# A change to a kernel

A Trainium2 kernel in Tile for eight cores. Each change is traced through the code before it is run; then its result is given, and at the end why.

## The reference

~~~python
import jax, jax.numpy as jnp
from jax import lax
import numpy as np
D_MODEL = 1024
BATCH = 1
SEQ = 2048
DEPTH = 1
POOL_WINDOWS = (2, 4, 8, 16)
POOL_GROUPS = len(POOL_WINDOWS)
POOL_GROUP_DIM = D_MODEL // 8
POOL_WIDTH = POOL_GROUPS * POOL_GROUP_DIM
HGRN_HEAD_DIM = 128
HGRN_HEADS = D_MODEL // HGRN_HEAD_DIM
HGRN_WIDTH = HGRN_HEADS * HGRN_HEAD_DIM
CHUNK = 64
NORM_EPS = 1e-6
IN_SIZES = (POOL_WIDTH, POOL_WIDTH, HGRN_WIDTH, HGRN_WIDTH, HGRN_WIDTH, HGRN_WIDTH, D_MODEL, D_MODEL)
IN_WIDTH = sum(IN_SIZES)
kernel_name = "hybrid_pool_hgrn2_gated_block"
def rms_norm(x, g):
    xf = x.astype(jnp.float32)
    y = xf * lax.rsqrt(jnp.mean(xf * xf, axis=-1, keepdims=True) + NORM_EPS)
    return (y * g.astype(jnp.float32)).astype(x.dtype)
def multiscale_pool(u):
    b, s, _ = u.shape
    uf = u.astype(jnp.float32)
    csum = lax.cumsum(uf, axis=1)
    pos = jnp.arange(s, dtype=jnp.float32) + 1.0
    outs = []
    for gi, w in enumerate(POOL_WINDOWS):
        sl = slice(gi * POOL_GROUP_DIM, (gi + 1) * POOL_GROUP_DIM)
        cg = csum[:, :, sl]
        prev = jnp.pad(cg, ((0, 0), (w, 0), (0, 0)))[:, :s]
        count = jnp.minimum(pos, float(w))[None, :, None]
        outs.append((cg - prev) / count - uf[:, :, sl])
    return jnp.stack(outs, axis=2)
def _hgrn2_chunk_step(state, inp):
    q, k, v, logf = inp
    cum = jnp.cumsum(logf, axis=2)
    o_inter = jnp.einsum('bhtk,bhkv->bhtv', q * jnp.exp(cum), state)
    c = q.shape[2]
    causal = jnp.tril(jnp.ones((c, c), dtype=bool))[:, :, None]
    diff = cum[:, :, :, None, :] - cum[:, :, None, :, :]
    decay = jnp.where(causal, jnp.exp(jnp.minimum(diff, 0.0)), 0.0)
    scores = jnp.sum(q[:, :, :, None, :] * k[:, :, None, :, :] * decay, axis=-1)
    o = o_inter + jnp.einsum('bhts,bhsv->bhtv', scores, v)
    last = cum[:, :, -1:, :]
    new_state = (jnp.exp(last[:, :, 0, :])[..., None] * state
                 + jnp.einsum('bhsk,bhsv->bhkv', k * jnp.exp(last - cum), v))
    return new_state, o
def hgrn2(q, k, v, logf):
    b, s, h, dk = q.shape
    n = s // CHUNK
    def to_chunks(t):
        return t.reshape(b, n, CHUNK, h, t.shape[-1]).transpose(1, 0, 3, 2, 4)
    state0 = jnp.zeros((b, h, dk, v.shape[-1]), jnp.float32)
    _, o = lax.scan(_hgrn2_chunk_step, state0,
                    (to_chunks(q), to_chunks(k), to_chunks(v), to_chunks(logf)))
    return o.transpose(1, 0, 3, 2, 4).reshape(b, s, h, v.shape[-1])
def setup_float32(seed: int = 0) -> dict:
    key = jax.random.key(0)
    ks = jax.random.split(key, 16)
    L, D = DEPTH, D_MODEL
    nrm = jax.random.normal
    return {
        "x": nrm(ks[0], (BATCH, SEQ, D), jnp.float32),
        "c": nrm(ks[1], (BATCH, D), jnp.float32),
        "w_ada": nrm(ks[2], (L, D, 3 * D), jnp.float32) * (0.5 * D ** -0.5),
        "b_ada": nrm(ks[3], (L, 3 * D), jnp.float32) * 0.02,
        "g_pre": 1.0 + 0.02 * nrm(ks[4], (L, D), jnp.float32),
        "g_post": 1.0 + 0.02 * nrm(ks[5], (L, D), jnp.float32),
        "w_in": nrm(ks[6], (L, D, IN_WIDTH), jnp.float32) * D ** -0.5,
        "pool_w": nrm(ks[7], (L, POOL_GROUPS, POOL_GROUP_DIM, POOL_GROUP_DIM), jnp.float32) * POOL_GROUP_DIM ** -0.5,
        "pool_scale": 1.0 + 0.02 * nrm(ks[8], (L, POOL_WIDTH), jnp.float32),
        "lb_logits": nrm(ks[9], (L, HGRN_WIDTH), jnp.float32),
        "hgrn_norm_g": 1.0 + 0.02 * nrm(ks[10], (L, HGRN_HEAD_DIM), jnp.float32),
        "w_pool_o": nrm(ks[11], (L, POOL_WIDTH, D), jnp.float32) * POOL_WIDTH ** -0.5,
        "w_hgrn_o": nrm(ks[12], (L, HGRN_WIDTH, D), jnp.float32) * HGRN_WIDTH ** -0.5,
        "w_out": nrm(ks[13], (L, D, D), jnp.float32) * D ** -0.5,
    }
def reference_float32(x, c, w_ada, b_ada, g_pre, g_post, w_in, pool_w, pool_scale, lb_logits,
              hgrn_norm_g, w_pool_o, w_hgrn_o, w_out):
    b, s, d = x.shape
    p = jax.nn.softmax(lb_logits.astype(jnp.float32), axis=0)
    lower_bounds = jnp.cumsum(p, axis=0) - p[0:1]
    split_idx = np.cumsum(IN_SIZES)[:-1].tolist()
    c_act = jax.nn.silu(c)
    for l in range(DEPTH):
        ada = c_act @ w_ada[l] + b_ada[l]
        shift, scale, gate = jnp.split(ada[:, None, :], 3, axis=-1)
        h = rms_norm(x, g_pre[l]) * (1.0 + scale) + shift
        (pv, pg, hq, hf, hi, hg, mg_pool, mg_hgrn) = jnp.split(h @ w_in[l], split_idx, axis=-1)
        pooled = multiscale_pool(pv)
        pooled = jnp.einsum('bsgc,gcd->bsgd', pooled, pool_w[l].astype(jnp.float32))
        pooled = pooled.reshape(b, s, POOL_WIDTH) * pool_scale[l]
        branch_a = (pooled.astype(x.dtype) * jax.nn.silu(pg)) @ w_pool_o[l]
        shp = (b, s, HGRN_HEADS, HGRN_HEAD_DIM)
        lb = jnp.clip(lower_bounds[l], 0.0, 1.0).reshape(HGRN_HEADS, HGRN_HEAD_DIM)
        zf = hf.astype(jnp.float32).reshape(shp)
        f = lb + (1.0 - lb) * jax.nn.sigmoid(zf)
        logf = jnp.log(jnp.maximum(f, 1e-30))
        k = 1.0 - f
        q = jax.nn.silu(hq.astype(jnp.float32)).reshape(shp)
        v = hi.astype(jnp.float32).reshape(shp)
        o = hgrn2(q, k, v, logf)
        o = rms_norm(o, hgrn_norm_g[l]).astype(x.dtype).reshape(b, s, HGRN_WIDTH)
        branch_b = (o * jax.nn.silu(hg)) @ w_hgrn_o[l]
        merged = jax.nn.sigmoid(mg_pool) * branch_a + jax.nn.sigmoid(mg_hgrn) * branch_b
        y = merged @ w_out[l]
        x = x + gate * rms_norm(y, g_post[l])
    return x
_drawn_inputs = setup_float32
def setup_float32(seed=0):
    import zlib
    import numpy as np
    out = dict(_drawn_inputs(seed))
    spreads = {}
    factors = {'g_pre': 6.838, 'g_post': 22.411, 'pool_scale': 26.62, 'hgrn_norm_g': 64.0}
    for name, (base, spread) in spreads.items():
        noise = np.random.default_rng([zlib.crc32(name.encode()), seed]).standard_normal(out[name].shape)
        drawn = base * np.exp(spread * noise) if base else spread * noise
        out[name] = __import__('jax').numpy.asarray(drawn.astype(out[name].dtype))
    for name, factor in factors.items():
        out[name] = (out[name] * factor).astype(out[name].dtype)
    return out
def setup_inputs():
    return {k: jnp.asarray(v).astype(jnp.bfloat16) for k, v in setup_float32(0).items()}
def reference(**inputs):
    out = reference_float32(**{k: v.astype(jnp.float32) for k, v in inputs.items()})
    return jax.tree.map(lambda v: v.astype(jnp.bfloat16), out)
~~~

## The kernel

This version passes the check below.

~~~python
import ml_dtypes
import numpy as np
import concourse.bass as bass
from concourse import mybir
from concourse.libnrt import PhysicalAddress, get_dma_mask_from_physical, logical_to_physical_core_id
BF = mybir.dt.bfloat16
F32 = mybir.dt.float32
U8 = mybir.dt.uint8
ACT = mybir.ActivationFunctionType
OP = mybir.AluOpType
NCORE = 8
D = 1024
KT = 8
P = 128
HALF = 1024
HALO = 16
EPS = 1e-6
WINDOWS = (2, 4, 8, 16)
MASKED = (1, 2, 4, 8)
def input_shard_spec():
    m = ("core_a", "core_b", "hbm")
    return {"w_ada": (None, m, None), "c": (None, m)}
def _level_masks():
    out = np.zeros((P, len(MASKED), 8, 64), np.uint8)
    s = np.arange(P)[:, None]
    r = np.arange(64)[None, :]
    for i, b in enumerate(MASKED):
        t = (r // b) * 2 * b + b + r % b
        m = (s // (2 * b) == t // (2 * b)) & (s % (2 * b) < b)
        out[:, i, :, :] = m[:, None, :]
    return out.reshape(P, -1)
def _same_token(m, dtype):
    i = np.arange(P)
    return (i[:, None] % m == i[None, :] % m).astype(dtype)
def _core_table():
    tab = np.zeros((NCORE, 4 * HALO + 2), np.float32)
    for r in range(NCORE):
        pos = r * P + np.arange(HALO) + 1.0
        for g, w in enumerate(WINDOWS):
            tab[r, g * HALO : (g + 1) * HALO] = 1.0 / np.minimum(pos, w)
        tab[r, 64] = 0.0 if r == 0 else 1.0
        tab[r, 65] = 1.0
    return tab
def kernel(tc, ins, outs):
    nc = tc.nc
    V, S, G, T = nc.vector, nc.scalar, nc.gpsimd, nc.tensor
    out = outs[0]
    ident_d = nc.inline_tensor(np.eye(P, dtype=np.float32).astype(ml_dtypes.bfloat16), name="ident_bf")
    mask_d = nc.inline_tensor(_level_masks(), name="lvl_masks")
    pair_d = nc.inline_tensor(_same_token(64, ml_dtypes.bfloat16), name="same_token")
    quad_d = nc.inline_tensor(_same_token(32, np.float32), name="same_token4")
    tab_d = nc.inline_tensor(_core_table(), name="core_tab")
    pid = nc.sync.partition_id()
    import contextlib
    with contextlib.ExitStack() as es:
        cst = es.enter_context(tc.sbuf_pool(name="cst", bufs=1))
        wp = es.enter_context(tc.sbuf_pool(name="wp", bufs=1))
        hp = es.enter_context(tc.sbuf_pool(name="hp", bufs=1))
        wk = es.enter_context(tc.sbuf_pool(name="wk", bufs=2))
        pmm = es.enter_context(tc.psum_pool(name="pmm", bufs=3))
        ptr = es.enter_context(tc.psum_pool(name="ptr", bufs=2))
        psc = es.enter_context(tc.psum_pool(name="psc", bufs=2))
        po = es.enter_context(tc.psum_pool(name="po", bufs=1))
        hand = {mybir.EngineType.PE, mybir.EngineType.SP, mybir.EngineType.Activation}
        start = contextlib.ExitStack()
        start.enter_context(tc.manual_schedule(engines=hand | {mybir.EngineType.Pool, mybir.EngineType.DVE}))
        x = ins["x"]
        w_in = ins["w_in"]
        xo = cst.tile([P, 2, D], BF, name="xo")
        xh = cst.tile([2 * HALO, D], BF, name="xh")
        crow = cst.tile([1, P], BF, name="crow")
        rows = cst.tile([48, P], BF, name="rows")
        ident = cst.tile([P, P], BF, name="ident")
        masks = cst.tile([P, 4, 512], U8, name="masks")
        tab = cst.tile([P, 66], F32, name="tab")
        mhalf = cst.tile([P, 8], F32, name="mhalf")
        epsb = cst.tile([P, 1], F32, name="epsb")
        pair = cst.tile([P, P], BF, name="pair")
        quad = cst.tile([P, P], F32, name="quad")
        gp4 = cst.tile([P, 256], BF, name="gp4")
        gp2 = cst.tile([P, 512], BF, name="gp2")
        wada = wp.tile([P, 3 * D], BF, name="wada", tag="w8", bufs=6)
        wh = wp.tile([P, KT, 4, P], BF, name="wh")
        wmg = [wp.tile([P, KT, 512], BF, name=f"wmg{i}", tag="w8", bufs=6) for i in range(4)]
        wpv = wp.tile([P, KT, 512], BF, name="wpv", tag="w8", bufs=6)
        wpg = wp.tile([P, KT, 512], BF, name="wpg", tag="w8", bufs=6)
        poolw = wp.tile([P, 4, P], BF, name="poolw")
        wpo = wp.tile([P, 4, D], BF, name="wpo", tag="w8", bufs=6)
        hall = [hp.tile([P, NCORE, KT, P], BF, name=f"hall{h}", tag="h16", bufs=2) for h in range(2)]
        dma = nc.sync.dma_start
        gdma = nc.gpsimd.dma_start
        def after(inst, on):
            tc.add_manual_dep(
                inst.ins,
                on.ins.name,
                mybir.DependencyInfo(mybir.DependencyClass.Sync, mybir.DependencyReason.DATA),
                reason="load order",
            )
            return inst
        def wcols(lo, n):
            return w_in[0, :, lo : lo + n].rearrange("(k p) n -> p k n", p=P)
        def load_wh(j, lo=0, hi=KT):
            src = w_in[0, lo * P : hi * P, bass.ds(pid * P + 1024 * (j + 1), P)]
            return dma(out=wh[:, lo:hi, j, :], in_=src.rearrange("(k p) n -> p k n", p=P))
        nc.scalar.dma_start(out=ident[:], in_=ident_d[:, :])
        dma(out=crow[:], in_=ins["c"][:, :])
        for i in range(2):
            dma(out=wada[:, i * D : (i + 1) * D], in_=ins["w_ada"][0, :, i * D : (i + 1) * D])
        dma(out=xo[:, 0, :], in_=x[0, bass.ds(pid * P, P), :])
        dma(out=xo[:, 1, :], in_=x[0, bass.ds(pid * P + HALF, P), :])
        dma(out=xh[0:HALO, :], in_=x[0, bass.ds((pid * P + 2 * HALF - HALO) % (2 * HALF), HALO), :])
        dma(out=xh[HALO:, :], in_=x[0, bass.ds(pid * P + HALF - HALO, HALO), :])
        load_wh(1, 0, 4)
        G.memset(mhalf[:], -0.5)
        G.memset(epsb[:], EPS)
        gdma(out=rows[0:8, :], in_=ins["g_pre"].rearrange("a (k p) -> (a k) p", p=P))
        gdma(out=rows[8:16, :], in_=ins["g_post"].rearrange("a (k p) -> (a k) p", p=P))
        gdma(out=rows[16:20, :], in_=ins["pool_scale"].rearrange("a (k p) -> (a k) p", p=P))
        gdma(out=rows[20:21, :], in_=ins["hgrn_norm_g"][:, :])
        gdma(out=rows[21:45, :], in_=ins["b_ada"].rearrange("a (k p) -> (a k) p", p=P))
        ada_own = [cst.tile([P, n], F32, name=f"ada_own{n}") for n in (16, 8)]
        adab = cst.tile([P, NCORE + 1, 16], F32, name="adab")
        adac = [adab[:, 0:NCORE, :], cst.tile([P, NCORE, 8], F32, name="adac8")[:]]
        hts2 = hp.tile([P, 2, KT, P], BF, name="hts2")
        hts = [hts2[:, h] for h in range(2)]
        hpl = hp.tile([P, KT, 2 * P + 2 * HALO], BF, name="hpl")
        hth = hpl[:, :, 2 * P :]
        og = [hp.tile([P, NCORE, P], BF, name=f"og{h}") for h in range(2)]
        ogr = [hp.tile([P, NCORE, P], BF, name=f"ogr{h}") for h in range(2)]
        ces = contextlib.ExitStack()
        coll = ces.enter_context(
            tc.collective(
                replica_groups=[list(range(NCORE))],
                shared_outs=[adac[0], adac[1], hall[0][:], hall[1][:], ogr[0][:], ogr[1][:]],
                sems=8,
            )
        )
        sem = coll.sems
        srcs = [xo[:, 0, :], xo[:, 1, :], xh[:]]
        ss = cst.tile([P, 4], F32, name="ss")
        rs = cst.tile([P, 3], F32, name="rs")
        xp = {}
        ON_ACT = (2, 3, 5, 7)
        def square(i):
            n = P if i < 2 else 2 * HALO
            sq = wk.tile([P, D], BF, name="sq", tag="tmp", bufs=4)
            if i == 0:
                S.activation(sq[:, 0:512], srcs[0][:, 0:512], ACT.Square, scale=1.0 / 32, accum_out=ss[:, 0:1])
                V.tensor_tensor_reduce(
                    sq[:, 512:], srcs[0][:, 512:], srcs[0][:, 512:], 1.0 / D, EPS, OP.mult, OP.add, accum_out=ss[:, 3:4]
                )
                return
            S.activation(sq[0:n, :], srcs[i], ACT.Square, scale=1.0 / 32, accum_out=ss[0:n, i : i + 1])
        def rstd(i):
            if i < 2:
                S.activation(rs[:, i : i + 1], ss[:, i : i + 1], ACT.Sqrt, bias=epsb[:] if i else ss[:, 3:4])
                return
            V.tensor_scalar_add(rs[:, i : i + 1], ss[:, i : i + 1], EPS)
            G.tensor_tensor(rs[:, i : i + 1], rs[:, i : i + 1], mhalf[:, 0:1], OP.pow)
        def normed(i):
            n = P if i < 2 else 2 * HALO
            xn = wk.tile([P, D], BF, name="xn", tag="tmp", bufs=4)
            pools = (ptr, ptr, pmm, pmm) if i == 0 else (psc, psc) if i == 1 else (ptr, ptr)
            tags = {id(ptr): "tr", id(pmm): "mm", id(psc): "sc"}
            ts = [pl.tile([P, 4, n], BF, name="xp", tag=tags[id(pl)]) for pl in pools]
            for a in range(2):
                V.tensor_scalar(xn[0:n, a * 512 : a * 512 + 512], srcs[i][0:n, a * 512 : a * 512 + 512], rs[0:n, i : i + 1], None, OP.mult)
                for k in ((0, 1, 2, 3), (4, 6, 5, 7))[a]:
                    on_act = k in ON_ACT
                    xp[i, k] = ts[on_act + (2 * a if i == 0 else 0)][:, 2 * a + (k % 2 if a == 0 else (k - 4) // 2), :]
                    T.transpose(xp[i, k], xn[0:n, k * P : (k + 1) * P], ident[0:n, 0:n])
        def modulate(i, ks):
            dst = hts[i] if i < 2 else hth
            for k in ks:
                src = xp[i, k]
                if k in ON_ACT:
                    S.activation(dst[:, k, :], src, ACT.Identity, bias=sh[:, k : k + 1], scale=am[:, k : k + 1])
                else:
                    V.tensor_scalar(dst[:, k, :], src, am[:, k : k + 1], sh[:, k : k + 1], OP.mult, OP.add)
        def spread(h, part, sg_):
            inc = coll.remote_dma_broadcast_einops(hall[h][:, :, part, :], hts[h][:, part, :], remote_sem=sg_, repeat="R p k f -> S p R k f")
            coll.wait_inc(sg_, inc, acquire=[hall[h][:, :, part, :]])
        wz = gp2
        G.memset(wz[:], 0.0)
        wt = po.tile([P, 512], F32, name="wt", tag="o")
        def spin(n, m=512):
            for _ in range(n):
                T.matmul(wt[:, 0:m], wz[:, 0:P], wz[:, 0:m], start=True, stop=True)
        V.memset(ss[:], 1.0)
        ccp = ptr.tile([P, 2], BF, name="ccp", tag="tr")
        T.transpose(ccp[:, 0:1], crow[:], ident[0:1, 0:1])
        ccol = cst.tile([P, 1], F32, name="ccol")
        V.tensor_copy(ccol[:], ccp[:, 0:1])
        csig = cst.tile([P, 1], F32, name="csig")
        S.activation(csig[:], ccol[:], ACT.Sigmoid)
        warmup = cst.tile([P, 2], BF, name="warmup")
        S.activation(warmup[:, 0:1], csig[:], ACT.Sqrt)
        cact = cst.tile([P, 1], BF, name="cact")
        V.tensor_mul(cact[:], ccol[:], csig[:])
        adap = psc.tile([P, 24], F32, name="adap", tag="sc")
        def ada_part(i, adap):
            lo, n = ((0, 16), (16, 8))[i]
            for j in range(lo, lo + n):
                T.matmul(adap[:, j : j + 1], wada[:, j * P : (j + 1) * P], cact[:], start=True, stop=True)
            return V.tensor_copy(ada_own[i][:], adap[:, lo : lo + n])
        def ada_share(i):
            inc = coll.remote_dma_broadcast_einops(adac[i], ada_own[i][:], remote_sem=sem[(0, 7)[i]], repeat="R p j -> S p R j")
            coll.wait_inc(sem[(0, 7)[i]], inc, acquire=[adac[i]])
        ada_done = ada_part(0, adap)
        spin(2)
        ada_share(0)
        square(0)
        rstd(0)
        square(1)
        rstd(1)
        for i in range(2):
            after(dma(out=wmg[0][:, :, i * 256 : (i + 1) * 256], in_=wcols(5120 + 256 * i, 256)), ada_done)
        load_wh(1, 4, 8)
        colp = pmm.tile([P, 48], BF, name="colp", tag="mm")
        T.transpose(colp[:, 0:45], rows[0:45, :], ident[0:45, 0:45])
        cols = cst.tile([P, 48], F32, name="cols")
        V.tensor_copy(cols[:, 0:45], colp[:, 0:45])
        V.tensor_copy(adab[:, 8, 0:8], colp[:, 21:29])
        V.tensor_scalar_add(adab[:, 8, 8:16], colp[:, 29:37], 1.0)
        spin(3)
        V.reciprocal(rs[:, 0:1], rs[:, 0:1])
        normed(0)
        adaf = cst.tile([P, 24], F32, name="adaf")
        V.tensor_reduce(adaf[:, 0:16], adab[:].rearrange("p r j -> p j r"), op=OP.add, axis=mybir.AxisListType.X)
        sh = adaf
        am = cst.tile([P, 8], F32, name="am")
        V.tensor_mul(am[:], adaf[:, 8:16], cols[:, 0:8])
        V.reciprocal(rs[:, 1:2], rs[:, 1:2])
        modulate(0, range(0, 4))
        spread(0, slice(0, 4), sem[1])
        modulate(0, range(4, 6))
        spread(0, slice(4, 6), sem[5])
        modulate(0, range(6, 8))
        spread(0, slice(6, 8), sem[6])
        S.activation(warmup[:, 1:2], am[:, 0:1], ACT.Sigmoid)
        mark = cst.tile([P, 1], BF, name="mark")
        begun = V.tensor_copy(mark[:], hts[0][:, 7, 0:1])
        after(load_wh(0), begun)
        load_wh(2)
        load_wh(3)
        dma(out=wada[:, 2 * D :], in_=ins["w_ada"][0, :, 2 * D :])
        gates = hp.tile([P, 16, 2, P], BF, name="gates")
        halves = {}
        READY = (0, 2, 1, 3, 4, 5, 6, 7)
        def gate_half(h, pair_):
            if pair_ == 0:
                halves[h] = [
                    pmm.tile([P, 2, P], F32, name="mg", tag="mm"),
                    (pmm if h else po).tile([P, 2, P], F32, name="mg", tag="mm" if h else "o"),
                ]
            for k in READY:
                for i in range(2):
                    m = 2 * pair_ + i
                    T.matmul(halves[h][i][:, pair_, :], wmg[0][:, k, m * P : (m + 1) * P], hts[h][:, k, :], start=k == 0, stop=k == KT - 1)
            if pair_ == 1:
                for i in range(2):
                    S.activation(gates[:, i:4:2, h, :], halves[h][i][:], ACT.Sigmoid)
        def gate_group(i, j):
            mg = pmm.tile([P, 2, 2, P], F32, name="mg", tag="mm")
            for m in range(2):
                for k in range(KT):
                    T.matmul(mg[:, m], wmg[i][:, k, (2 * j + m) * P : (2 * j + m + 1) * P], hts2[:, :, k, :], start=k == 0, stop=k == KT - 1)
            lo = 4 * i + 2 * j
            S.activation(gates[:, lo : lo + 2], mg[:], ACT.Sigmoid)
        gate_half(0, 0)
        normed(1)
        modulate(1, range(8))
        square(2)
        gate_half(0, 1)
        gate_half(1, 0)
        gate_half(1, 1)
        rstd(2)
        normed(2)
        modulate(2, range(8))
        dma(out=masks[:], in_=mask_d[:, :].rearrange("p (l n) -> p l n", l=4))
        dma(out=tab[:], in_=tab_d[bass.ds(pid, 1), :].partition_broadcast(P))
        hold = cst.tile([P, 1], BF, name="hold")
        for h in range(2):
            V.tensor_copy(hpl[:, :, h * P : (h + 1) * P], hts[h])
        held = G.tensor_copy(hold[:], hth[:, 0, 0:1])
        spread(1, slice(0, KT), sem[2])
        after(dma(out=wpv[:], in_=wcols(0, 512)), held)
        dma(out=wmg[1][:], in_=wcols(5632, 512))
        dma(out=poolw[:], in_=ins["pool_w"][0].rearrange("g c d -> c g d"))
        dma(out=wmg[2][:], in_=wcols(6144, 512))
        dma(out=wpg[:], in_=wcols(512, 512))
        dma(out=wmg[3][:], in_=wcols(6656, 512))
        dma(out=wpo[:], in_=ins["w_pool_o"][0].rearrange("(k p) n -> p k n", p=P))
        start.close()
        late = contextlib.ExitStack()
        late.enter_context(tc.manual_schedule(engines=hand))
        gpb = cst.tile([P, D], BF, name="gpb")
        class Head:
            pass
        CL = 2
        def chunks(tl, n):
            return tl[:, n * 512 : (n + 1) * 512].rearrange("p (g t c) -> p g c t", t=P, c=CL)
        def by_group(ps):
            return ps[:].rearrange("p (g c) t -> p g c t", c=CL)
        def chunk(tl, cc):
            return tl[:].rearrange("p (g t c) -> p g t c", t=P, c=CL)[:, cc // CL, :, cc % CL]
        def head_tiles(h):
            s = Head()
            s.h = h
            s.zf = {}
            s.q0 = wk.tile([P, HALF], BF, name="q0")
            s.qs = wk.tile([P, HALF], BF, name="qs")
            s.ks = wk.tile([P, HALF], BF, name="ks")
            s.ff = wk.tile([P, HALF], F32, name="ff")
            s.fb = wk.tile([P, HALF], BF, name="fb")
            s.vt = wk.tile([P, 8, P], BF, name="vt")
            s.sg = wk.tile([P, 8, P], BF, name="sg")
            return s
        def zf_part(s, n, ks):
            if ks[0] == 0:
                s.zf[n] = pmm.tile([P, 4, P], F32, name="zf", tag="mm")
            for k in ks:
                T.matmul(s.zf[n][:], wh[:, k, 1, :], hall[s.h][:, 4 * n : 4 * n + 4, k, :], start=k == 0, stop=k == KT - 1)
        def zf_group(s, n, ks=range(KT)):
            zf_part(s, n, ks)
            zf = s.zf[n]
            ms = slice(512 * n, 512 * n + 512)
            S.activation(chunks(s.ff, n), by_group(zf), ACT.Sigmoid)
            S.activation(chunks(s.ks, n), by_group(zf), ACT.Sigmoid, scale=-1.0)
            V.tensor_scalar_max(s.fb[:, ms], s.ff[:, ms], 1e-30)
            G.tensor_scalar_max(s.ff[:, ms], s.ff[:, ms], 1e-30)
            if n == 1:
                s.tf = [s.ff]
                s.tb = [s.fb]
                b = 2
                while b <= P:
                    tv = s.tf[-1][:].rearrange("p (n two c) -> p n two c", two=2, c=CL)
                    tn = wk.tile([P, HALF // b], F32, name=f"t{b}", bufs=1)
                    G.tensor_tensor(tn[:].rearrange("p (n c) -> p n c", c=CL), tv[:, :, 0, :], tv[:, :, 1, :], OP.mult)
                    s.tf.append(tn)
                    b *= 2
        def zq_group(s, n):
            zq = pmm.tile([P, 4, P], F32, name="zq", tag="mm")
            for k in range(KT):
                T.matmul(zq[:], wh[:, k, 0, :], hall[s.h][:, 4 * n : 4 * n + 4, k, :], start=k == 0, stop=k == KT - 1)
            sgq = wk.tile([P, 4, P], F32, name="sgq", tag="tmp", bufs=4)
            S.activation(sgq[:], zq[:], ACT.Sigmoid)
            V.tensor_mul(chunks(s.q0, n), by_group(zq), by_group(sgq))
            if n == 1:
                V.tensor_mul(s.qs[:], s.q0[:], s.fb[:])
        def zv_group(s, c2):
            zv = pmm.tile([P, 2, 256], F32, name="zv", tag="mm")
            for j in range(2):
                for k in range(KT):
                    T.matmul(zv[:, j, :], hall[s.h][:, 2 * c2 + j, k, :], wh[:, k, 2:4, :], start=k == 0, stop=k == KT - 1)
            S.copy(s.vt[:, 2 * c2 : 2 * c2 + 2, :], zv[:, :, 0:P])
            sgg = wk.tile([P, 2, P], F32, name="sgg")
            S.activation(sgg[:], zv[:, :, P:], ACT.Sigmoid)
            zg = wk.tile([P, 2, P], F32, name="zg")
            S.copy(zg[:], zv[:, :, P:])
            G.tensor_mul(s.sg[:, 2 * c2 : 2 * c2 + 2, :], zg[:], sgg[:])
        carry = [None]
        def attention(s):
            h = s.h
            sc = wk.tile([P, 8, P], BF, name="sc")
            scf = sc[:].rearrange("p c t -> p (c t)")
            for n in range(2):
                p0 = psc.tile([P, 4, P], F32, name="p0", tag="sc")
                for c in range(4):
                    T.matmul(p0[:, c, :], chunk(s.ks, 4 * n + c), chunk(s.q0, 4 * n + c), start=True, stop=True)
                V.tensor_mul(sc[:, 4 * n : 4 * n + 4, :], p0[:], ident[:].unsqueeze(1).to_broadcast([P, 4, P]))
            yield
            b = 1
            li = 0
            while b <= 64:
                m = P // (2 * b)
                mm = m * 8 // CL
                pl = psc.tile([P, 8, 64], F32, name="pl", tag="sc")
                for c in range(8):
                    qv = chunk(s.qs, c).rearrange("p (n two b) -> p n two b", two=2, b=b)[:, :, 1, :]
                    T.matmul(pl[:, c, :], chunk(s.ks, c), qv, start=True, stop=True)
                if b < 64:
                    tb = wk.tile([P, HALF // (2 * b)], BF, name=f"tb{2 * b}", bufs=1)
                    S.copy(tb[:], s.tf[li + 1][:])
                    s.tb.append(tb)
                tv = s.tb[li][:].rearrange("p (n two c) -> p n two c", two=2, c=CL)
                qv = s.qs[:].rearrange("p (n two b c) -> p n two b c", two=2, b=b, c=CL)[:, :, 1]
                kv = s.ks[:].rearrange("p (n two b c) -> p n two b c", two=2, b=b, c=CL)[:, :, 0]
                V.tensor_mul(qv, qv, tv[:, :, 0:1, :].to_broadcast([P, mm, b, CL]))
                V.tensor_mul(kv, kv, tv[:, :, 1:2, :].to_broadcast([P, mm, b, CL]))
                if b <= 8:
                    dst = scf.rearrange("p (n two b) -> p n two b", two=2, b=b)[:, :, 1, :]
                    plv = pl[:].rearrange("p c (n b) -> p (c n) b", b=b)
                    V.copy_predicated(dst, masks[:, li, :].rearrange("p (n b) -> p n b", b=b), plv)
                else:
                    for i in range(m):
                        lo = 2 * b * i
                        S.copy(sc[lo : lo + b, :, lo + b : lo + 2 * b], pl[lo : lo + b, :, b * i : b * i + b])
                b *= 2
                li += 1
                yield
            kp = ptr.tile([P, 8, P], BF, name="kp", tag="tr")
            for c in range(8):
                T.transpose(kp[:, c, :], chunk(s.ks, c), ident[:])
            kt = wk.tile([P, 8, P], BF, name="kt", bufs=1)
            S.copy(kt[:], kp[:])
            yield
            sb = wk.tile([P, 8, P], BF, name="sb", bufs=1)
            last = s.tf[-1]
            for n in range(2):
                ds = ptr.tile([P, 4, P], F32, name="ds", tag="tr")
                for c in range(4):
                    T.matmul(ds[:, c, :], kt[:, 4 * n + c, :], s.vt[:, 4 * n + c, :], start=True, stop=True)
                for c in range(4):
                    cc = 4 * n + c
                    if carry[0] is not None:
                        G.tensor_copy(sb[:, cc, :], carry[0][:])
                    sf = wk.tile([P, P], F32, name="sf", bufs=4)
                    if carry[0] is None:
                        V.tensor_copy(sf[:], ds[:, c, :])
                    else:
                        V.scalar_tensor_tensor(sf[:], carry[0][:], last[:, cc : cc + 1], ds[:, c, :], OP.mult, OP.add)
                    carry[0] = sf
            yield
            so = cst.tile([P, 8], F32, name=f"so{h}")
            yield
            for n in range(2):
                op = (po if n == 0 else ptr).tile([P, 4, P], F32, name="op", tag="o" if n == 0 else "tr")
                for c in range(4):
                    cc = 4 * n + c
                    inter = not (h == 0 and cc == 0)
                    T.matmul(op[:, c, :], sc[:, cc, :], s.vt[:, cc, :], start=True, stop=not inter)
                    if inter:
                        T.matmul(op[:, c, :], chunk(s.qs, cc), sb[:, cc, :], start=False, stop=True)
                osq = wk.tile([P, 4, P], BF, name="osq", tag="tmp", bufs=4)
                for c in range(4):
                    cc = 4 * n + c
                    S.activation(osq[:, c, :], op[:, c, :], ACT.Square, scale=P**-0.5, accum_out=so[:, cc : cc + 1])
                sn = slice(4 * n, 4 * n + 4)
                G.tensor_scalar_add(so[:, sn], so[:, sn], EPS)
                G.tensor_tensor(so[:, sn], so[:, sn], mhalf[:, 0:4], OP.pow)
                yield
                yield
                on = wk.tile([P, 4, P], F32, name="on", tag="tmp", bufs=4)
                for c in range(4):
                    S.activation(on[:, c, :], op[:, c, :], ACT.Copy, scale=so[:, 4 * n + c : 4 * n + c + 1])
                G.tensor_mul(og[h][:, sn, :], on[:], s.sg[:, sn, :])
            if h == 0:
                ada_share(1)
            inc = coll.remote_dma_broadcast_einops(ogr[h][:], og[h][:], remote_sem=sem[3 + h], rearrange="R p S v -> S p R v")
            coll.wait_inc(sem[3 + h], inc, acquire=[ogr[h][:]])
        pa = hp.tile([P, 4, 2 * P], BF, name="pa")
        seg = HALO + P
        pst = {}
        def pool_v(g):
            w = WINDOWS[g]
            pv = pmm.tile([P, 512], F32, name="pv", tag="mm")
            gs = slice(g * P, (g + 1) * P)
            for k in range(KT):
                T.matmul(pv[:, 0 : 2 * P + 2 * HALO], wpv[:, k, gs], hpl[:, k, :], start=k == 0, stop=k == KT - 1)
            u = wk.tile([P, 2, seg], F32, name="u")
            V.tensor_copy(u[:, :, HALO:], pv[:, 0:256].rearrange("p (h t) -> p h t", h=2))
            V.tensor_mul(
                u[:, :, 0:HALO],
                pv[:, 256 : 256 + 2 * HALO].rearrange("p (h t) -> p h t", h=2),
                tab[:, 64:66].unsqueeze(2).to_broadcast([P, 2, HALO]),
            )
            cur = u
            st = 1
            while st < w:
                nx = wk.tile([P, 2, seg], F32, name=f"ws{st}", tag="ws")
                lo = 2 * st - 1
                V.tensor_tensor(nx[:, :, lo:], cur[:, :, lo:], cur[:, :, lo - st : seg - st], OP.add)
                cur = nx
                st *= 2
            pl_ = wk.tile([P, 1, HALO], F32, name="pl_")
            V.tensor_tensor(pl_[:, 0, 0:HALO], cur[:, 0, HALO : 2 * HALO], tab[:, g * HALO : (g + 1) * HALO], OP.mult)
            pb = wk.tile([P, 2, P], BF, name="pb")
            V.scalar_tensor_tensor(pb[:], cur[:, :, HALO:], 1.0 / w, u[:, :, HALO:], OP.mult, OP.subtract)
            V.tensor_sub(pb[:, 0, 0:HALO], pl_[:, 0, 0:HALO], u[:, 0, HALO : 2 * HALO])
            pst[g] = pb
        def pool_g(g):
            gs = slice(g * P, (g + 1) * P)
            pg = pmm.tile([P, 2, P], F32, name="pg", tag="mm")
            for k in range(KT):
                T.matmul(pg[:], wpg[:, k, gs], hts2[:, :, k, :], start=k == 0, stop=k == KT - 1)
            sp = wk.tile([P, 2, P], F32, name="sp")
            S.activation(sp[:], pg[:], ACT.Sigmoid)
            V.tensor_mul(sp[:], sp[:], pg[:])
            pst[g] = (pst[g], sp)
        def pool_p(g):
            pb, sp = pst[g]
            pp = ptr.tile([P, 2, P], F32, name="pp", tag="tr")
            T.matmul(pp[:], poolw[:, g, :], pb[:], start=True, stop=True)
            V.scalar_tensor_tensor(pa[:, g, :], pp[:].rearrange("p h t -> p (h t)"), cols[:, 16 + g : 17 + g], sp[:].rearrange("p h t -> p (h t)"), OP.mult, OP.mult)
        ma = hp.tile([P, 8, 2, P], BF, name="ma")
        def branch_a(j):
            ba = pmm.tile([P, 4, P], F32, name="ba", tag="mm")
            for m in range(4):
                for g in range(4):
                    T.matmul(ba[:, m, :], wpo[:, g, (4 * j + m) * P : (4 * j + m + 1) * P], pa[:, g, 0:P], start=g == 0, stop=g == 3)
            V.tensor_mul(ma[:, 4 * j : 4 * j + 4, 0, :], ba[:], gates[:, 4 * j : 4 * j + 4, 0, :])
        bas = {}
        def branch_a2(i):
            for n in range(2):
                bas[i, n] = (pmm if i else ptr).tile([P, 4, 64], F32, name="ba2", tag="mm" if i else "tr")
                for m in range(4):
                    for g in range(4):
                        T.matmul(
                            bas[i, n][:, m, :],
                            wpo[:, g, (4 * n + m) * P : (4 * n + m + 1) * P],
                            pa[:, g, P + 64 * i : P + 64 * i + 64],
                            start=g == 0,
                            stop=g == 3,
                        )
        def gated(i, n):
            ts = slice(64 * i, 64 * i + 64)
            cs = slice(4 * n, 4 * n + 4)
            V.tensor_mul(ma[:, cs, 1, ts], bas[i, n][:], gates[:, cs, 1, ts])
        mbs, ots, yps = {}, {}, {}
        def o_in(h):
            gp_ = ptr.tile([P, 8, P], BF, name="gp_", tag="tr")
            for k in range(KT):
                T.transpose(gp_[:, k, :], ogr[h][:, k, :], ident[:])
            ots[h] = wk.tile([P, 8, P], BF, name="ot", tag="omt", bufs=2)
            S.activation(ots[h][:], gp_[:], ACT.Copy, scale=cols[:, 20:21])
            mbs[h] = wk.tile([P, 8, P], BF, name="mb", tag="q0")
        gens = []
        def tick():
            for g in list(reversed(gens)):
                try:
                    next(g)
                except StopIteration:
                    gens.remove(g)
        s0 = head_tiles(0)
        for ks in (range(0, 4), range(4, 6)):
            for n in range(2):
                zf_part(s0, n, ks)
        for n in range(2):
            zf_group(s0, n, range(6, 8))
        for n in range(2):
            zq_group(s0, n)
        zv_group(s0, 0)
        gens.append(attention(s0))
        tick()
        for c2 in range(1, 4):
            zv_group(s0, c2)
            tick()
        s1 = head_tiles(1)
        for n in range(2):
            zf_group(s1, n)
            tick()
            zq_group(s1, n)
            tick()
        zv_group(s1, 0)
        gens.append(attention(s1))
        tick()
        for c2 in range(1, 4):
            zv_group(s1, c2)
            tick()
        ada_part(1, psc.tile([P, 24], F32, name="adap", tag="sc"))
        who = hp.tile([P, KT, D], BF, name="who", tag="h16", bufs=2)
        wout = hp.tile([P, KT, D], BF, name="wout", tag="h16", bufs=2)
        dma(out=who[:], in_=ins["w_hgrn_o"][0].rearrange("(k p) n -> p k n", p=P))
        dma(out=wout[:], in_=ins["w_out"][0].rearrange("(k p) n -> p k n", p=P))
        dma(out=pair[:], in_=pair_d[:, :])
        dma(out=quad[:], in_=quad_d[:, :])
        def gate_rows():
            gp = cst.tile([P, 8], BF, name="gp")
            V.tensor_reduce(adaf[:, 16:24], adac[1].rearrange("p r j -> p j r"), op=OP.add, axis=mybir.AxisListType.X)
            V.tensor_add(adaf[:, 16:24], adaf[:, 16:24], cols[:, 37:45])
            V.tensor_mul(gp[:], adaf[:, 16:24], cols[:, 8:16])
            return gp
        def gate_vector(gp):
            gpp = pmm.tile([8, P], F32, name="gpp", tag="mm")
            T.matmul(gpp[:], gp[:], ident[:], start=True, stop=True)
            gpr = cst.tile([8, P], BF, name="gpr")
            V.tensor_copy(gpr[:], gpp[:])
            gpd = nc.dram_tensor("gate_row", [1, D], BF)
            dma(out=gpd[:, :].rearrange("a (k p) -> (a k) p", p=P), in_=gpr[:])
            dma(out=gpb[:], in_=gpd[:, :].partition_broadcast(P))
            for n in range(2):
                dma(out=gp2[64 * n : 64 * n + 64, :], in_=gpd[:, 512 * n : 512 * n + 512].partition_broadcast(64))
            for e in range(4):
                dma(out=gp4[32 * e : 32 * e + 32, :], in_=gpd[:, colq[e] : colq[e] + 256].partition_broadcast(32))
        colq = [512 * (e % 2) + 256 * (e // 2) for e in range(4)]
        for step in "V0 m10 G0 V1 m11 P0 G1 V2 m20 P1 G2 V3 m21 P2 G3 m30 O0 P3 m31".split():
            a = int(step[1])
            if step == "G3":
                gpr = gate_rows()
            if step == "P3":
                gate_vector(gpr)
            if step[0] == "V":
                pool_v(a)
            elif step[0] == "G":
                pool_g(a)
            elif step[0] == "P":
                pool_p(a)
                continue
            elif step[0] == "O":
                o_in(a)
                continue
            else:
                gate_group(a, int(step[2]))
            tick()
        while gens:
            tick()
        late.close()
        es.enter_context(tc.manual_schedule(engines=hand | {mybir.EngineType.DVE}))
        colq = [512 * (e % 2) + 256 * (e // 2) for e in range(4)]
        S.activation(hold[:], gates[:, 15, 1, 0:1], ACT.Sqrt)
        for j in range(2):
            branch_a(j)
        ces.close()
        outb = [
            wk.tile([P, D], BF, name="outb0", tag="qs"),
            wk.tile([P, 512], BF, name="outb1", tag="ks"),
            wk.tile([P, 256], BF, name="outb2", tag="fb"),
            wk.tile([P, 256], BF, name="outb3", tag="vt"),
        ]
        recv = [[wp.tile([P, 4, D], BF, name=f"recv{h}{j}", tag="w8", bufs=6) for j in range(2)] for h in range(2)]
        x2 = wk.tile([P, 512], BF, name="x2", tag="sg")
        x4 = wk.tile([P, 2, 256], BF, name="x4", tag="kt", bufs=1)
        for e in range(2):
            dma(out=x2[64 * e : 64 * e + 64, :], in_=x[0, bass.ds(pid * P + HALF, 64), 512 * e : 512 * e + 512])
        for g in range(2):
            for e in range(4):
                dma(
                    out=x4[32 * e : 32 * e + 32, g, :],
                    in_=x[0, bass.ds(pid * P + HALF + 64 + 32 * g, 32), colq[e] : colq[e] + 256],
                )
        recvq = wp.tile([P, 2, 4, 512], BF, name="recvq", tag="w8", bufs=6)
        landings = [recv[h][j][:] for h in range(2) for j in range(2)] + [recvq[:]]
        for h in range(2):
            for j in range(2):
                dma(out=recv[h][j][:, 0, 0:64], in_=x[0, 0:P, 0:64])
        dma(out=recvq[:, 0, 0, 0:64], in_=x[0, 0:P, 0:64])
        gat = es.enter_context(tc.collective(replica_groups=[list(range(NCORE))], shared_outs=landings, sems=12))
        def landing(g, j):
            if g < 2:
                return recv[g][j][0 : (P, 64)[g]]
            return recvq[64 * (g - 2) : 64 * (g - 1), j]
        def source(g, n):
            return outb[0][:, pieces[0][n]] if g == 0 else outb[g][64 * n : 64 * n + 64, :]
        def sem_of(g, n, j):
            return gat.sems[4 * g + 2 * n + j if g < 2 else 4 + 2 * g + j]
        expect = {}
        pieces = [(slice(0, 512), slice(512, 1024))] * 2 + [(slice(0, 256), slice(256, 512))] * 2
        def send(*groups):
            for arm in tc.SwitchCoreId([mybir.EngineType.Pool], n=128):
                rank = arm.logical % NCORE
                base = arm.logical - rank
                phys = [logical_to_physical_core_id(base + r, arm.node_id_4) for r in range(NCORE)]
                dst = PhysicalAddress.from_phys(phys[0], node_id=arm.node_id_4)
                incs = [bin(get_dma_mask_from_physical(p, phys[0])).count("1") for p in phys]
                j = rank // 4
                for g in groups:
                    if rank > 0 or g > 1:
                        for n, sl in enumerate(pieces[g]):
                            gat.remote_dma(
                                landing(g, j)[:, rank % 4, sl],
                                source(g, n),
                                remote_sem=sem_of(g, n, j),
                                pid=dst.pnc,
                                routing_id=dst.rid,
                                dma_engine_mask=get_dma_mask_from_physical(phys[rank], phys[0]),
                            )
                    if rank == 0:
                        if g == 0:
                            gat.wait_entry_barrier(synchronizes=landings)
                        if g < 2:
                            expect[g] = (sum(incs[1:4]), sum(incs[4:8]))
                        else:
                            expect[g] = (2 * sum(incs[0:4]), 2 * sum(incs[4:8]))
        def collect(g):
            whole = [slice(0, 512)]
            for n, sl in enumerate(pieces[g] if g < 2 else whole):
                for j in range(2):
                    for arm in tc.SwitchCoreId([mybir.EngineType.Pool], n=128):
                        if arm.logical % NCORE == 0:
                            gat.wait_inc(sem_of(g, n, j), expect[g][j], acquire=[landing(g, j)[:, :, sl]])
            rows_ = out[0, HALF * (g > 0) : HALF * (g > 0) + HALF, :].rearrange("(r p) d -> p r d", p=P)
            if g < 2:
                rows_ = rows_[0 : (P, 64)[g]]
                with tc.If(pid == 0):
                    for n, sl in enumerate(pieces[g]):
                        if g == 0 or n == 0:
                            for i in range(n, n + 1 + g):
                                dma(out=rows_[:, 0, pieces[g][i]], in_=source(g, i))
                        for j in range(2):
                            lo = 1 - j
                            dma(out=rows_[:, 4 * j + lo : 4 * j + 4, sl], in_=landing(g, j)[:, lo:, sl])
                return
        def store4():
            rows_ = out[0, HALF:, :].rearrange("(r p) d -> p r d", p=P)
            with tc.If(pid == 0):
                for g in (2, 3):
                    for j in range(2):
                        for e in range(2):
                            dma(
                                out=rows_[32 * g : 32 * g + 32, 4 * j : 4 * j + 4, 512 * e : 512 * e + 512],
                                in_=landing(g, j)[32 * e : 32 * e + 32],
                            )
        def branch_b(h, n):
            bb = pmm.tile([P, 4, P], F32, name="bb", tag="mm")
            for i in range(4):
                for k in range(KT):
                    T.matmul(bb[:, i, :], who[:, k, (4 * n + i) * P : (4 * n + i + 1) * P], ots[h][:, k, :], start=k == 0, stop=k == KT - 1)
            tm = wk.tile([P, 4, P], BF, name="tm", tag="tmp", bufs=4)
            V.tensor_mul(tm[:], bb[:], gates[:, 8 + 4 * n : 12 + 4 * n, h, :])
            V.tensor_add(mbs[h][:, 4 * n : 4 * n + 4, :], tm[:], ma[:, 4 * n : 4 * n + 4, h, :])
        banks = ((0, 512), (512, 256), (768, 256))
        def project(h, n, ks):
            lo, w = banks[n]
            if ks[0] == 0:
                yps[h, n] = (psc if n < 2 else pmm).tile([P, w], F32, name="yp", tag="sc" if n < 2 else "mm")
            for k in ks:
                T.matmul(yps[h, n][:], mbs[h][:, k, :], wout[:, k, lo : lo + w], start=k == 0, stop=k == KT - 1)
        subs = ((0, 320), (320, 192))
        def project2(n, ks):
            lo, w = subs[n]
            first = (1, n) not in yps
            if first:
                yps[1, n] = psc.tile([P, w], F32, name="yq", tag="sc")
            for k in ks:
                for e in range(2):
                    T.matmul(
                        yps[1, n][64 * e : 64 * e + 64, :],
                        mbs[1][:, k, 0:64],
                        wout[:, k, 512 * e + lo : 512 * e + lo + w],
                        start=first and k == ks[0],
                        stop=not first and k == ks[-1],
                    )
        def project4(g, ks):
            first = g not in yps
            if first:
                yps[g] = pmm.tile([P, 256], F32, name="yf", tag="mm")
            for k in ks:
                for e in range(4):
                    T.matmul(
                        yps[g][32 * e : 32 * e + 32, :],
                        mbs[1][:, k, 32 * g : 32 * g + 32],
                        wout[:, k, colq[e] : colq[e] + 256],
                        start=k == 0,
                        stop=k == KT - 1,
                    )
        bbs = {}
        def merge(g, ms):
            bbs[g, ms[0]] = pmm.tile([P, 4, 64], F32, name="bh", tag="mm")
            for m in ms:
                for k in range(KT):
                    T.matmul(
                        bbs[g, ms[0]][:, m - ms[0], :],
                        who[:, k, m * P : m * P + P],
                        ots[1][:, k, 64 * g : 64 * g + 64],
                        start=k == 0,
                        stop=k == KT - 1,
                    )
        def join(g, ms):
            lo, n = ms[0], len(ms)
            ts = slice(64 * g, 64 * g + 64)
            tm = wk.tile([P, 4, 64], BF, name="tm", tag="tmp", bufs=4)
            V.tensor_mul(tm[:, 0:n], bbs[g, lo][:, 0:n], gates[:, 8 + lo : 8 + lo + n, 1, ts])
            V.tensor_add(mbs[1][:, lo : lo + n, ts], tm[:, 0:n], ma[:, lo : lo + n, 1, ts])
        def inverse(ysum):
            yr = wk.tile([P, 1], F32, name="yri", bufs=4)
            S.activation(yr[:], ysum[:], ACT.Sqrt, bias=epsb[:])
            V.reciprocal(yr[:], yr[:])
            return yr
        def square2(yss, yt, n):
            lo, w = subs[n]
            ysq = wk.tile([P, 512], BF, name="ysq", tag="tmp", bufs=4)
            S.activation(ysq[:, 0:w], yps[1, n][:], ACT.Square, scale=1.0 / 32, accum_out=yss[:, n : n + 1])
            V.tensor_mul(yt[:, lo : lo + w], yps[1, n][:], gp2[:, lo : lo + w])
        yss4, yts4 = {}, {}
        def square4(g):
            yss4[g] = wk.tile([P, 1], F32, name="yss4")
            yts4[g] = wk.tile([P, 256], F32, name="yt4", tag="ff")
            ysq = wk.tile([P, 512], BF, name="ysq", tag="tmp", bufs=4)
            S.activation(ysq[:, 0:256], yps[g][:], ACT.Square, scale=1.0 / 32, accum_out=yss4[g][:])
            V.tensor_mul(yts4[g][:], yps[g][:], gp4[:])
        lo4, hi4 = range(0, 4), range(4, 8)
        def finish():
            ys = wk.tile([P, 3], F32, name="ys")
            yr = wk.tile([P, 1], F32, name="yr")
            yt = wk.tile([P, D], F32, name="yt", tag="ff")
            for n, (lo, w) in enumerate(banks):
                yp = yps[0, n]
                ysq = wk.tile([P, 512], BF, name="ysq", tag="tmp", bufs=4)
                S.activation(ysq[:, 0:w], yp[:], ACT.Square, scale=1.0 / 32, accum_out=ys[:, n : n + 1])
                if n == 1:
                    V.tensor_scalar(yr[:], ys[:, 0:1], ys[:, 1:2], EPS, OP.add, OP.add)
                elif n == 2:
                    S.activation(yr[:], ys[:, 2:3], ACT.Sqrt, bias=yr[:])
                V.tensor_mul(yt[:, lo : lo + w], yp[:], gpb[:, lo : lo + w])
            V.reciprocal(yr[:], yr[:])
            for n, sl in enumerate(pieces[0]):
                V.scalar_tensor_tensor(outb[0][:, sl], yt[:, sl], yr[:], xo[:, 0, sl], OP.mult, OP.add)
                if n == 0:
                    for i, ms in enumerate((lo4, hi4)):
                        gated(0, i)
                        join(0, ms)
            send(0)
            collect(0)
        branch_b(0, 0)
        branch_b(0, 1)
        o_in(1)
        for ks in (lo4, hi4):
            for n in range(3):
                project(0, n, ks)
        branch_a2(0)
        merge(0, lo4)
        merge(0, hi4)
        finish()
        for ks in (lo4, hi4):
            for n in range(2):
                project2(n, ks)
        yss2 = wk.tile([P, 2], F32, name="yss2")
        yhl = wk.tile([P, 4], BF, name="yhl")
        yt2 = wk.tile([P, 512], F32, name="yt2", tag="ff")
        square2(yss2, yt2, 0)
        square2(yss2, yt2, 1)
        G.tensor_copy(yhl[:, 0:2], yss2[:])
        G.tensor_sub(yhl[:, 2:4], yss2[:], yhl[:, 0:2])
        branch_a2(1)
        for n in range(2):
            gated(1, n)
        ysum = ptr.tile([P, 1], F32, name="ysum", tag="tr")
        for n in range(4):
            T.matmul(ysum[:], pair[:], yhl[:, n : n + 1], start=n == 0, stop=n == 3)
        yr2 = inverse(ysum)
        V.scalar_tensor_tensor(outb[1][:], yt2[:], yr2[:], x2[:], OP.mult, OP.add)
        parts = (lo4, range(4, 6), range(6, 8))
        for ms in parts:
            merge(1, ms)
        for ms in parts:
            join(1, ms)
        for ks in parts:
            project4(2, ks)
        sums = {}
        def total4(g):
            sums[g] = ptr.tile([P, 1], F32, name="ysum", tag="tr")
            T.matmul(sums[g][:], quad[:], yss4[g][:], start=True, stop=True)
        def out4(g):
            yr4 = inverse(sums[g])
            V.scalar_tensor_tensor(outb[g][:], yts4[g][:], yr4[:], x4[:, g - 2, :], OP.mult, OP.add)
        square4(2)
        project4(3, range(0, 6))
        total4(2)
        project4(3, range(6, 8))
        out4(2)
        square4(3)
        total4(3)
        out4(3)
        send(1, 2, 3)
        for g in (1, 2, 3):
            collect(g)
        store4()
~~~

## The check

Each version is built for the chip and then run in the instruction-level simulator with its race detector on. The run must end, and the outputs must be finite and agree with the reference within bounds. A version can fail by a data race, a semaphore race, a deadlock, NaN or inf, wrong values, a read of memory that it has not written, or a refusal by the build. The simulator fills memory that was never written with NaN and refuses most reads of bytes that still belong to an earlier tile. Tile gives a tile its slot at its first write; tiles of one tag take their slots in the order in which the code first writes them, while other ready work may be reordered; a deadlock over slots is found when the kernel is built.

## Change 1, to the kernel above

~~~diff
--- before.py
+++ after.py
@@ -150,13 +150,15 @@
                     sq[:, 512:], srcs[0][:, 512:], srcs[0][:, 512:], 1.0 / D, EPS, OP.mult, OP.add, accum_out=ss[:, 3:4]
                 )
                 return
+            if i == 2:
+                V.tensor_tensor_reduce(sq[0:n, :], srcs[i], srcs[i], 1.0 / D, EPS, OP.mult, OP.add, accum_out=ss[0:n, 2:3])
+                return
             S.activation(sq[0:n, :], srcs[i], ACT.Square, scale=1.0 / 32, accum_out=ss[0:n, i : i + 1])
         def rstd(i):
             if i < 2:
                 S.activation(rs[:, i : i + 1], ss[:, i : i + 1], ACT.Sqrt, bias=epsb[:] if i else ss[:, 3:4])
                 return
-            V.tensor_scalar_add(rs[:, i : i + 1], ss[:, i : i + 1], EPS)
-            G.tensor_tensor(rs[:, i : i + 1], rs[:, i : i + 1], mhalf[:, 0:1], OP.pow)
+            G.tensor_tensor(rs[:, i : i + 1], ss[:, i : i + 1], mhalf[:, 0:1], OP.pow)
         def normed(i):
             n = P if i < 2 else 2 * HALO
             xn = wk.tile([P, D], BF, name="xn", tag="tmp", bufs=4)
@@ -209,6 +211,7 @@
         ada_done = ada_part(0, adap)
         spin(2)
         ada_share(0)
+        G.tensor_tensor(mhalf[:, 1:2], epsb[:], mhalf[:, 0:1], OP.pow)
         square(0)
         rstd(0)
         square(1)
~~~

### Trace

1. Hunks in order.
 - `square(2)`: the ScalarE Square into `ss[0:n, 2:3]` becomes `V.tensor_tensor_reduce(sq[0:n, :], srcs[i], srcs[i], 1.0 / D, EPS, OP.mult, OP.add, accum_out=ss[0:n, 2:3])`, n = 32, tag "tmp" (4 slots).
 - `rstd(2)`: the VectorE add of EPS into `rs[:, 2:3]` goes; the GpSimd pow reads `ss[:, 2:3]` directly.
 - After `ada_share(0)`: a GpSimd pow writes `mhalf[:, 1:2]` from `epsb[:]` and `mhalf[:, 0:1]`.

2. Shapes of the new reduce. `srcs[2]` is `xh[:]`, [32, 1024] bf16; `sq[0:32, :]` is [32, 1024]; the accumulator is [32, 1] fp32. Both inputs start at partition 0, the same quadrant, so the Trainium skill's VectorE hang condition on two SBUF inputs in different quadrants is not met. All operands are SBUF. The same instruction with the same scalar slots already stands in `square(0)`, on [128, 512], so the form is one the builder takes; here the free size is 1024 rather than 512 and the partitions 32 rather than 128.

3. Value of the reduce. In `square(0)` the accumulator `ss[:, 3:4]` serves as the bias of `Sqrt(ss[:,0:1] + ss[:,3:4])`, and no other EPS enters there. So the seed EPS is added once and 1.0/D scales each product. For i = 2, ss[:,2] = sum(x²)/1024 + EPS. The old chain gave sum((x/32)²) + EPS, the same number. Dropping the add is therefore consistent.

4. Partitions 32..127 of `ss[:, 2:3]`. Does the pow read unwritten bytes? `V.memset(ss[:], 1.0)` precedes `square(0)` on the DVE and covers [128, 4]. Rows 32..127 hold 1.0, and 1.0^-0.5 = 1.0. The former version relied on 1.0 + EPS in these rows; the new one gets 1.0. Only `rs[0:n, 2:3]` is used by `normed(2)`. Finite and unused.

5. First write of `rs[:, 2:3]`. Formerly V wrote it, then G in place; now G alone writes all 128 rows, before `normed(2)` reads rows 0..31. The tile `rs` has been opened by `rstd(0)` on ScalarE. Dependencies V(ss) → G(pow) → V(tensor_scalar) cross engines, and Tile draws semaphores from the access history. `manual_schedule` fixes the order of five engines; the cross-engine waits in that region already depend on tracking, as with `rs` from S to V in `V.reciprocal(rs[:, 0:1], rs[:, 0:1])`.

6. Order on the DVE queue. The sequence around `square(2)` is `normed(1)`, `modulate(1)`, then the new reduce, then `normed(2)`. Could the reduce wait on something behind it? It needs `xh` (DMA, early) and a "tmp" slot. Tmp first writes: sq0, sq1, xn0, xn1, sq2, xn2. With four slots sq2 reuses sq0's slot, whose accessors are S and V in `square(0)`, both long past. xn2 takes sq1's slot, whose sole writer is ScalarE `square(1)`, earlier than `normed(0)`. No cycle. Later, `sgq` takes further slots in turn, freed after sq2's VectorE write and xn2's transposes; each of these is earlier in its queue.

7. Is sq2 slot release affected by ordering between engines? `sq` in `square(0)` is written partly by S and partly by V; release depends on all accessors, so V writing sq2 waits for S's write of sq0. ScalarE ran that before `rstd(0)`, ahead of all DVE work in question.

8. The added pow: inputs `epsb` [128, 1] and `mhalf[:, 0:1]`, output `mhalf[:, 1:2]`, fp32 SBUF on GpSimd, the same form as the existing pow with in1 `mhalf[:, 0:1]`. Both inputs were filled by `G.memset` earlier. 1e-6^-0.5 = 1000, finite. So column 1 becomes 1000 rather than -0.5.

9. Who else reads `mhalf[:, 1:2]`? In `attention`: `G.tensor_tensor(so[:, sn], so[:, sn], mhalf[:, 0:4], OP.pow)`. Columns 0..3 serve as exponents, with `sn = slice(4 * n, 4 * n + 4)`. For n = 0, cc = 1 and for n = 1, cc = 5 take exponent 1000. Does anything restore column 1? `G.memset(mhalf[:], -0.5)` occurs once, before the pow; no later write to `mhalf` is printed.

10. Effect. `so[:, 1]` = (mean of o² + EPS)^1000. For a mean below about 0.9 this underflows to 0; for a mean above about 1.093 (e^88.7/1000) it exceeds fp32 and becomes inf. v is a unit-scale projection of a modulated h with g_pre factor 6.838, so h has magnitude near 7 and v likewise; q and k add scale. Over 128 tokens per column, 8 heads and two halves, means well above 1.1 are to be expected, so inf arises.

11. Propagation: `S.activation(on[:, c, :], op[:, c, :], ACT.Copy, scale=so[...])` gives ±inf; `G.tensor_mul(og...)` stores inf in bf16. The who matmuls can produce NaN.

12. Ranking: steps 2 to 7 close; step 9's overwrite is certain on any schedule, since the column is read by GpSimd after being written. The forecast is non-finite values, first inf in `so`; finite wrong values would need every mean below 1.09.

Verdict before the run: it produces NaN or inf (chance of passing: 3 in 100).

### Result

The version produced NaN or inf.

~~~text
concourse.bass_interp.WorkerFailure: Worker process crashed during simulation: 1 (exit code 1), 2 (exit code 1), 3 (exit code 1), 4 (exit code 1), 5 (exit code 1), 6 (exit code 1), 7 (exit code 1), 8 (exit code 1)
Worker 1 raised bass_rust.NonfiniteError: so0_918 has 128 nonfinite elements, 100%
(The other workers' errors are in this exception's `raised`, and on stderr.)
~~~

## Trying a fix

Step 9 found this, with step 10's arithmetic: `so0_918` is `so` for h = 0, and 128 elements at 100% fits one [128, 1] column of it, likely `so[:, 1:2]`. The added pow needs a destination that nobody reads; `mhalf` columns 4 to 7 are such.

~~~diff
--- before.py
+++ after.py
@@ -212,5 +212,5 @@
         spin(2)
         ada_share(0)
-        G.tensor_tensor(mhalf[:, 1:2], epsb[:], mhalf[:, 0:1], OP.pow)
+        G.tensor_tensor(mhalf[:, 4:5], epsb[:], mhalf[:, 0:1], OP.pow)
         square(0)
         rstd(0)
~~~

Every printed reader of `mhalf` takes column 0 or columns 0 to 3, so all exponents are -0.5 again, while the early GpSimd pow and the VectorE reduce stay. No tile, slot or byte is added, and the written 1000 is finite. The remaining risk is a second fault in the reduce for i = 2, hidden so far: its seed or its 32 partitions. The same form in `square(0)` makes that unlikely. Chance of passing: 93 in 100.

The patched version passed the check.

The run confirms that an unread destination is enough: the patched version passed, though it was not run on a chip. The patch cures the fault. It adds no ordering between engines and gives up nothing of the change, since the early pow, `square(2)` on VectorE and the shorter `rstd(2)` all stay. No run tested those hunks one by one. The printed code shows no second overwrite of `mhalf` to mend.

## Why change 1 failed

The deciding rule comes from the code: the elements of a constant that a later instruction still reads must not be overwritten with another value before that read. The patched version still writes into `mhalf`, but into a column that nobody reads. Before the change `G.memset(mhalf[:], -0.5)` was the only write to `mhalf`, and that alone protected the wide read in `attention`. Tile orders the accesses but does not keep a value.

A chip would be harmed too, since the wrong exponent is ordinary data flow in the program; that is not run.

The trace in hindsight. The forecast was right. Step 9 decided it: it asked who else reads the written column and looked for a later write that restores it. Step 9's columns of `so` and step 10's limits hold when recounted.

Step 10 rested on an estimate of the size of `v`, not on a computed value; the result settles that the power left fp32. The path in step 11 through `on` and `og` was not shown, because the run stopped at `so0`. The rewritten `square(2)` and `rstd(2)` remain in the patched version, which agrees with steps 2 to 7. The trace named no second fault, and the runs showed none.

To carry over. When an added instruction writes into a column of a tile that was filled once as a constant, list every later read of that tile, wide slices such as `mhalf[:, 0:4]` included, and look for a write that restores the column before them.
